# A change to a kernel

A Trainium2 kernel in Tile. Each change is traced through the code before it is run; then its result is given, and at the end why.

## The inputs

From the reference program:

~~~python
D_MODEL = 1024
BATCH = 1
SEQ = 256
DEPTH = 1
D_PLE = 256
M_HEADS = 4
M_QK = 128
M_V = 256
M_WIDTH = M_HEADS * M_V
M_CHUNK = 64
CONV_W = 4
A_HEADS = 8
A_DH = 64
A_WIDTH = A_HEADS * A_DH
IDX_HEADS = 8
IDX_DH = 64
TOPK_MAX = 256
Q_BLOCK = 128
REL_BUCKETS = 32
REL_MAX_DIST = 128
D_MIX = M_WIDTH + A_WIDTH
EPS = 1e-6
PROJ_SIZES = [
    M_HEADS * M_QK,
    M_HEADS * M_QK,
    M_WIDTH,
    M_WIDTH,
    M_WIDTH,
    2 * M_HEADS,
    A_WIDTH,
    A_WIDTH,
    A_WIDTH,
    A_WIDTH,
    IDX_HEADS * IDX_DH,
    IDX_DH,
    IDX_HEADS,
]
PROJ_TOTAL = int(sum(PROJ_SIZES))
SPLIT_POINTS = [int(v) for v in np.cumsum(PROJ_SIZES)[:-1]]
DEPTH_2 = 2
N_MIXERS = 4
GATHER_CHUNK = 16
MAX_POS_OFFSET = 4096
MLA_HEADS = 8
MLA_NOPE = 128
MLA_ROPE = 64
MLA_V = 128
MLA_Q_RANK = 256
MLA_KV_RANK = 256
ROPE_BASE = 10000.0
MOBA_HEADS = 8
MOBA_HD = 128
MOBA_BLOCK = 256
MOBA_TOPK = 3
NSA_HEADS = 8
NSA_GROUPS = 2
NSA_HD = 128
NSA_CMP_LEN = 32
NSA_CMP_STRIDE = 16
def setup_inputs(seed=0):
    out = dict(first_inputs(seed))
    for name, value in second_inputs(seed + 1).items():
        if name != "x":
            out[name + "_2"] = value
    return out
def setup_inputs(seed=0):
    import zlib
    import numpy as np
    out = dict(_drawn_inputs(seed))
    spreads = {}
    factors = {'ffn_conv_b_2': 8.0, 'mla_q_norm_2': 8.0, 'mla_kv_norm_2': 8.0}
    for name, (base, spread) in spreads.items():
        noise = np.random.default_rng([zlib.crc32(name.encode()), seed]).standard_normal(out[name].shape)
        drawn = base * np.exp(spread * noise) if base else spread * noise
        out[name] = __import__('jax').numpy.asarray(drawn.astype(out[name].dtype))
    for name, factor in factors.items():
        out[name] = (out[name] * factor).astype(out[name].dtype)
    return out
~~~

## The kernel

This version passes the check below. Parts that the changes do not touch are left out, as marked.

~~~python
import math
from contextlib import ExitStack, nullcontext
import numpy as np
import concourse.bass as bass
import concourse.tile as tile
from concourse import mybir
F32 = mybir.dt.float32
F32R = mybir.dt.float32r
I32 = mybir.dt.int32
AF = mybir.ActivationFunctionType
ALU = mybir.AluOpType
AX = mybir.AxisListType
PSUM = bass.MemoryType.PSUM
DRAM = bass.MemoryType.DRAM
P = 128
S = 256
D = 1024
KD = D // P
F = 2816
NF = F // P
BIG = 1.0e30
EPS = 1e-6
LN_EPS = 1e-5
ALPHA = 4.0 ** 0.25
MAGIC = 0x5F3759DF
N512 = (slice(0, 512), slice(512, 1024))
NW, NR = 4, 6
PS_BUFS = {"A": 4, "M": 3, "V": 1}
def blk(ap):
    return ap.rearrange("p (b c) -> p b c", b=2)
def rev(ap):
    return blk(ap)[:, :, ::-1]
class G:
    def __init__(self, ctx, tc, a):
        self.tc, self.nc, self.a = tc, tc.nc, a
        pool = lambda n, **kw: ctx.enter_context(tc.tile_pool(name=n, bufs=1, **kw))
        self.cp = pool("cp")
        self.sp = pool("stream")
        self.rp = pool("res")
        self.pp = pool("pp", space=PSUM)
        self.dp = pool("dp", space=DRAM)
        self.modrow = {}
        self.pending, self.marks = None, []
        self.queue, self.early, self.have = [], [], set()
    def ps(self, name, tag):
        return self.pp.tile([P, 512], F32, tag=tag, bufs=PS_BUFS[tag], name="ps_" + name)
    def t1(self, name, dt=F32):
        return self.wk.tile([P, S], dt, tag="t1", bufs=18, name=name)
    def t3(self, name, dt=F32):
        return self.wk.tile([P, 3 * P], dt, tag="t3", bufs=8, name=name)
    def b2(self, name, dt=F32):
        return self.wk.tile([P, 512], dt, tag="b2", bufs=8, name=name)
    def b4(self, name):
        return self.wk.tile([P, D], F32, tag="b4", bufs=2, name=name)
    def col(self, n, name):
        return self.rp.tile([P, n], F32, tag=f"col{n}", bufs=16, name=name)
    def xt(self, name):
        return self.rp.tile([P, D], F32, tag="xt", bufs=2, name=name)
    def b4r(self, name):
        return self.wk.tile([P, D], F32, tag="row", bufs=3, name=name)
    def row(self, src, name):
        t = self.b4r("row_" + name)
        self.nc.sync.dma_start(t, src.to_broadcast([P, D]))
        return t
    def quad(self, name, dt=F32R):
        t = self.rp.tile([P, 4, S], dt, tag="xq", bufs=8, name=name)
        return [t[:, k, :] for k in range(4)]
    def xs(self, name):
        h, l = (sum((self.quad(f"{name}{p}{i}") for i in range(2)), []) for p in "hl")
        return list(zip(h, l))
    def bg(self, n=1):
        while self.queue and (n or self.queue[0][1] is None):
            load, mm, fin = self.queue.pop(0)
            if mm is None:
                fin()
                continue
            mm(self.early.pop(0) if self.early else load())
            n -= 1
    def fetch(self, n):
        while n and self.queue and self.queue[0][1] is None:
            self.queue.pop(0)[2]()
        units = [q for q in self.queue if q[1] is not None]
        for load, _, _ in units[len(self.early):n]:
            self.early.append(load())
    def units(self, n):
        for _ in range(n):
            if self.queue and self.queue[0][1] is not None:
                load, mm, _ = self.queue.pop(0)
                mm(self.early.pop(0) if self.early else load())
    def bg_to(self, i, m):
        while (i, m) not in self.have:
            self.bg()
    def flush(self):
        todo, self.pending = self.pending, None
        if todo is not None:
            todo()
    def after_marks(self, ctx):
        for ins in self.marks:
            ctx.enter_context(self.tc.issue_after(ins.ins))
    def raw(self, name):
        return self.sp.tile([P, 2 * D], F32, tag="raw", bufs=NR, name="raw_" + name)
    def wload(self, w, k0, nk, c0, n, name):
        raw = self.raw(name)
        rv = raw[:, 0:nk * n].rearrange("p (k c) -> p k c", k=nk)
        self.nc.sync.dma_start(rv, w[k0 * P:(k0 + nk) * P, c0:c0 + n].rearrange("(k p) c -> p k c", p=P))
        return rv
    def split(self, src, name, spare=False):
        shape = src.shape[1:]
        n = int(np.prod(shape))
        if spare:
            t = self.sp.tile([P, 2 * D], F32R, tag="raw", bufs=NR, name="ws_" + name)
            hv, lv = t[:, 0:n], t[:, D:D + n]
        else:
            h, l = (self.sp.tile([P, D], F32R, tag=t, bufs=NW, name=f"{t}_{name}") for t in ("wh", "wl"))
            hv, lv = h[:, 0:n], l[:, 0:n]
        if len(shape) == 2:
            hv, lv = (t.rearrange("p (a b) -> p a b", a=shape[0]) for t in (hv, lv))
        self.nc.scalar.copy(hv, src)
        self.nc.vector.tensor_tensor(lv, src, hv.bitcast(F32), op=ALU.subtract)
        return hv, lv
    def hilo(self, src, name, to=None):
        h, l = to or (self.t1(name + "h", F32R), self.t1(name + "l", F32R))
        self.nc.scalar.copy(h, src)
        self.nc.vector.tensor_tensor(l, src, h.bitcast(F32), op=ALU.subtract)
        return h, l
    def mm3(self, ps, wh, wl, xh, xl, start, stop, chk=False):
        T = self.nc.tensor
        T.matmul(ps, wh, xh, start=start, stop=False, skip_group_check=chk)
        T.matmul(ps, wh, xl, start=False, stop=False, skip_group_check=chk)
        T.matmul(ps, wl, xh, start=False, stop=stop, skip_group_check=chk)
    def mm3t(self, ps, xh, xl, wh, wl, start, stop):
        T = self.nc.tensor
        T.matmul(ps, xh, wh, start=start, stop=False)
        T.matmul(ps, xh, wl, start=False, stop=False)
        return T.matmul(ps, xl, wh, start=False, stop=stop)
    def proj(self, w, c0, n, x, name, tag="M", korder=None):
        K = len(x)
        ks = korder or list(range(K))
        per = 2 if K <= 8 else 1
        parts = [ks[0:4], ks[4:12]] if K > 8 else [ks]
        for c in range(0, n, per):
            rv = self.wload(w, 0, K, c0 + c * P, per * P, f"{name}{c}")
            for j in range(per):
                ps = self.ps(f"{name}{c + j}", tag)
                for kk in parts:
                    wh, wl = self.split(rv[:, kk[0]:kk[0] + len(kk), j * P:(j + 1) * P], f"{name}{c + j}_{kk[0]}")
                    for i, k in enumerate(kk):
                        self.mm3(ps[:, 0:S], wh[:, i], wl[:, i], *x[k], k == ks[0], k == ks[-1])
                yield c + j, ps[:, 0:S]
    def proj_tok(self, w, c0, n, x, out, name, tick):
        K = len(x)
        for c in range(0, n, 512):
            pst = [self.ps(f"{name}{c}_{tb}", "M") for tb in range(2)]
            for k4 in range(0, K, 4):
                rv = self.wload(w, k4, 4, c0 + c, 512, f"{name}{c}_{k4}")
                for k2 in range(0, 4, 2):
                    wh, wl = self.split(rv[:, k2:k2 + 2, :], f"{name}{c}_{k4}_{k2}")
                    for kk in range(2):
                        k = k4 + k2 + kk
# ... lines 160 to 163 left out
            for tb in range(2):
                self.nc.scalar.copy(out[tb][:, c:c + 512], pst[tb])
    def halves(self, load, ks, x, acc, width, name, ends, done=None, fill=0):
        ws = {}
        for i, k in enumerate(ks):
# ... lines 169 to 189 left out
        if done is not None:
            self.pending = lambda: done(1)
    def tokens(self, w, x, groups, acc, done, name, c0=0, width=None, fill=0):
        width = width or N512
        load = self.loader(w, c0, width[-1].stop, name)
        for ks in groups:
            end = (done, fill) if ks is groups[-1] else ()
            self.halves(load, ks, x, acc, width, name, (groups[0][0], groups[-1][-1]), *end)
    def loader(self, w, c0, n, name):
        got = {}
        def load(k):
            if k not in got:
                k0 = k - k % 2
                rv = self.wload(w, k0, 2, c0, n, f"{name}{k0}")
                got[k0], got[k0 + 1] = rv[:, 0, :], rv[:, 1, :]
            return got[k]
        return load
    def pair(self, name, tag="A"):
        got = {}
        def acc(tb, n, w=512):
            if (tb, n) not in got:
                got[tb, n] = self.ps(f"{name}{tb}{n}", tag)
            return got[tb, n][:, 0:w]
        return acc
    def rsqrt(self, v, name, out=None):
        V = self.nc.vector
# ... lines 216 to 220 left out
        for _ in range(3):
# ... lines 222 to 226 left out
    def softmax(self, lg, pr, ps, mb, scale, name):
        V = self.nc.vector
        c = self.col(2, "sm" + name)
        V.tensor_tensor_reduce(lg, ps, mb, -scale, 3.0e38, op0=ALU.add, op1=ALU.min, accum_out=c[:, 0:1])
        self.nc.scalar.activation(pr, lg, AF.Exp, bias=c[:, 0:1], scale=-1.0, accum_out=c[:, 1:2])
        r = self.col(1, "smr" + name)
        V.reciprocal(r, c[:, 1:2])
        V.tensor_scalar(pr, pr, r, None, op0=ALU.mult)
    def colsum(self, ps, q, src, c, start, stop):
        self.nc.tensor.matmul(ps[32 * q:32 * q + 32, c:c + S], self.ones[:, 0:32], src, start=start, stop=stop,
                              skip_group_check=True, tile_position=(0, 32 * q))
    def transposed(self, src, name, tag="M"):
        out = []
        for q in range(2):
            ps = self.ps(f"{name}{q}", tag)
            for j in range(4):
                k = 4 * q + j
                self.nc.tensor.transpose(ps[:, j * P:(j + 1) * P], src[:, k * P:(k + 1) * P], self.ident)
            out.append(ps)
        return out
    def feed(self, src, tbs, ks, scale, shift, x, name):
        A, V = self.nc.scalar, self.nc.vector
        n = P * len(tbs)
        per = 512 // n
        for i, k in enumerate(ks):
            if i % per == 0:
                ps = self.ps(f"{name}{tbs[0]}{k}", "M")
                for j in range(per):
                    for e, tb in enumerate(tbs):
                        kk = ks[i + j] * P
                        self.nc.tensor.transpose(ps[:, j * n + e * P:j * n + (e + 1) * P], src[tb][:, kk:kk + P], self.ident)
            t = slice(tbs[0] * P, tbs[0] * P + n)
            tt = self.wk.tile([P, S], F32, tag="ft", bufs=2, name=f"{name}f{tbs[0]}{k}")[:, 0:n]
# ... lines 260 to 263 left out
    def mask(self, name, fill, base, cm, step, cmp=ALU.is_ge, pool=None):
        t = (pool or self.cp).tile([P, P], F32, tag=name, name=name)
        self.nc.gpsimd.memset(t, 0.0)
        self.nc.gpsimd.affine_select(t, t, [[step, P]], cmp, fill, base=base, channel_multiplier=cm)
        return t
    def columns(self, parts, name, tag):
        nc = self.nc
        n = sum(r.shape[0] for r in parts)
        t = self.wk.tile([P, P], F32, tag="rows", bufs=3, name="rows" + name)
# ... lines 273 to 276 left out
        ps = self.ps("cols" + name, tag)
        nc.tensor.transpose(ps[:, 0:n], t[0:n, :], self.ident[0:n, 0:n])
        c = self.cp.tile([P, n], F32, tag="cols" + name, name="cols" + name)
        nc.vector.tensor_copy(c, ps[:, 0:n])
        return c
def vec(ap, s):
    return ap.rearrange(s, p=P)
def setup_first(g):
    nc, a = g.nc, g.a
    g.ident = g.mask("ident", 1.0, 0, 1, -1, cmp=ALU.not_equal)
    g.ones = g.cp.tile([P, P], F32, tag="ones", name="ones")
    nc.gpsimd.memset(g.ones, 1.0)
    g.norm_in = g.columns([vec(a["norm_in"][0], "(k p) -> k p")], "n", "M")
def setup_block1(g):
    nc, a, wk = g.nc, g.a, g.wk
    c = g.columns([vec(a["m_norm"][0], "(k p) -> k p"), vec(a["norm_final"], "(k p) -> k p"),
                   vec(a["conv_w"][0], "j (k p) -> (j k) p")], "0", "A")
    g.m_norm, g.norm_final = c[:, 0:8], c[:, 8:16]
    g.conv_w = c[:, 16:48].rearrange("p (j k) -> p j k", j=4)
    g.anti = g.mask("anti", 1.0, -(P - 1), 1, 1, cmp=ALU.not_equal, pool=wk)
    g.rmask = g.mask("rmask", -BIG, P - 1, -1, -1, pool=wk)
    g.gbias = wk.tile([16, 1], F32, tag="gbias", name="gbias")
    nc.gpsimd.memset(g.gbias, 0.0)
    nc.sync.dma_start(g.gbias[8:16, :], a["b_gate"][0].rearrange("(k o) -> k o", o=1))
    g.sel4 = wk.tile([4, 4, P], F32, tag="sel4", name="sel4")
    nc.vector.tensor_copy(g.sel4, g.ident[0:4, 0:4].unsqueeze(2).to_broadcast([4, 4, P]))
    g.zero4 = g.t1("zero4")[0:4]
    nc.gpsimd.memset(g.zero4, 0.0)
    oh = g.t3("oh")[0:32]
    rb = wk.tile([32, 8], F32, tag="rb", name="rb")
    nc.sync.dma_start(oh, a["buckets"])
    nc.sync.dma_start(rb, a["rel_bias"])
    ps = g.ps("relb", "A")
    nc.tensor.matmul(ps[0:8, 0:384], rb, oh, start=True, stop=True)
    row = g.t3("relrow")[0:8]
    nc.vector.tensor_copy(row, ps[0:8, 0:384])
    scr = g.dp.tile([8, 384], F32, tag="relscr", name="relscr")
    nc.gpsimd.dma_start(scr, row)
    g.relb = []
    for e in range(2):
        t = g.b4r(f"relb{e}").rearrange("p (h s) -> p h s", h=4)
        nc.gpsimd.dma_start(t, bass.AP(scr.tensor, scr.offset + 4 * e * 384, [[1, P], [384, 4], [1, S]]))
        g.relb += [t[:, h, :] for h in range(4)]
def setup_block2(g):
    nc, a, cp = g.nc, g.a, g.cp
    V, A = nc.vector, nc.scalar
    c1 = g.columns([vec(a["ln_g_2"], "i j (k p) -> (i j k) p"), vec(a["ln_b_2"], "i j (k p) -> (i j k) p"),
                    vec(a["mla_q_norm_2"][0], "(k p) -> k p"), vec(a["mla_kv_norm_2"][0], "(k p) -> k p"),
                    vec(a["c_2"][0], "(k p) -> k p")], "1", "A")
    g.ln_g = c1[:, 0:32].rearrange("p (i j k) -> p i j k", i=2, j=2)
    g.ln_b = c1[:, 32:64].rearrange("p (i j k) -> p i j k", i=2, j=2)
    g.lat_norm = c1[:, 64:68]
    cc = c1[:, 68:76]
    g.ffc, g.ffb = [], []
    for i in range(2):
        c2 = g.columns([vec(a["ffn_conv_w_2"][i], "j (k p) -> (j k) p"), vec(a["ffn_conv_b_2"][i], "(k p) -> k p")], f"2{i}", "A")
        g.ffc.append(c2[:, 0:66].rearrange("p (j k) -> p j k", j=3))
        g.ffb.append(c2[:, 66:88])
    th = g.col(8, "cth")
    A.activation(th, cc, AF.Tanh, scale=0.5)
    V.scalar_tensor_tensor(th, th, 1.0, cc, op0=ALU.add, op1=ALU.mult)
    g.crep = cp.tile([P, KD, 32], F32, tag="crep", name="crep")
    V.tensor_copy(g.crep, th.unsqueeze(2).to_broadcast([P, KD, 32]))
def rope_tables(g):
    nc, a, cp = g.nc, g.a, g.cp
    V, A, G_ = nc.vector, nc.scalar, nc.gpsimd
    pi32 = g.t1("pos_i", I32)
    nc.sync.dma_start(pi32, a["positions_2"].to_broadcast([P, S]))
    posb = g.t1("posb")
    g.tc.keep_in_program_order(V.tensor_copy(posb, pi32))
    invf = cp.tile([P, 1], F32, tag="invf", name="invf")
    nc.sync.dma_start(invf, a["inv_freq"])
    ang = g.t1("ang")
    V.tensor_scalar(ang, posb, invf, None, op0=ALU.mult)
    g.trig = []
    c1 = 6.28125
    c2 = float(np.float32(np.round((2 * math.pi - c1) * 2.0 ** 19) / 2.0 ** 19))
    c3 = float(np.float32(2 * math.pi - c1 - c2))
    for name, turn, add in (("cos", 0.25, math.pi / 2), ("sin", 0.0, 0.0)):
        ki = g.t1("rk" + name, I32)
        V.tensor_scalar(ki, ang, 1.0 / (2 * math.pi), turn, op0=ALU.mult, op1=ALU.add)
        kf = g.t1("rf" + name)
        V.tensor_copy(kf, ki)
        r = g.t1("rr" + name)
        V.scalar_tensor_tensor(r, kf, -c1, ang, op0=ALU.mult, op1=ALU.add)
        V.scalar_tensor_tensor(r, kf, -c2, r, op0=ALU.mult, op1=ALU.add)
        V.scalar_tensor_tensor(r, kf, -c3, r, op0=ALU.mult, op1=ALU.add)
        if add:
            V.tensor_scalar(r, r, add, None, op0=ALU.add)
        V.tensor_scalar(r, r, -3.1415925, 3.1415925, op0=ALU.max, op1=ALU.min)
        t = cp.tile([P, S], F32, tag=name, name=name)
        A.activation(t, r, AF.Sin)
        g.trig.append(t)
    g.perm = cp.tile([P, P], F32, tag="perm", name="perm")
    pv = g.perm.rearrange("p (b h j) -> p b h j", b=2, h=2)
    G_.memset(g.perm, 0.0)
    G_.affine_select(pv[:, :, 0, :], pv[:, :, 0, :], [[-64, 2], [-1, 32]], ALU.not_equal, -1.0, base=-32, channel_multiplier=1)
    G_.affine_select(pv[:, :, 1, :], pv[:, :, 1, :], [[-64, 2], [-1, 32]], ALU.not_equal, 1.0, base=0, channel_multiplier=1)
    g.cm2 = cp.tile([P, S], F32, tag="cm2", name="cm2")
    G_.memset(g.cm2, 0.0)
    G_.affine_select(g.cm2[:, P:S], g.cm2[:, P:S], [[-1, P]], ALU.is_ge, -BIG, base=0, channel_multiplier=1)
    poc = cp.tile([P, 2], I32, tag="poc", name="poc")
    with nc.allow_non_contiguous_dma("one column of positions"):
        nc.sync.dma_start(poc, a["positions_2"][0].rearrange("(b p) -> p b", p=P))
    pocf = cp.tile([P, 2], F32, tag="pocf", name="pocf")
    g.tc.keep_in_program_order(V.tensor_copy(pocf, poc))
    g.dist = []
    for tb in range(2):
        n = (tb + 1) * P
        d = cp.tile([P, n], F32, tag=f"dist{tb}", name=f"dist{tb}")
        e = g.t1(f"de{tb}")
        V.tensor_scalar(d, posb[:, 0:n], pocf[:, tb:tb + 1], None, op0=ALU.subtract)
        V.tensor_scalar(e[:, 0:n], d, -1.0, None, op0=ALU.mult)
        V.tensor_tensor(d, d, e[:, 0:n], op=ALU.min)
        V.tensor_tensor(d, d, g.cm2[:, S - n:S], op=ALU.add)
        g.dist.append(d)
def block1(g):
    nc, a = g.nc, g.a
    V, A, T, G_ = nc.vector, nc.scalar, nc.tensor, nc.gpsimd
# ... lines 396 to 399 left out
    with g.tc.manual_schedule():
# ... lines 401 to 405 left out
        for tb in range(2):
            ss.append(g.col(2, f"ss{tb}"))
            for n in range(2):
                c = slice(512 * n, 512 * n + 512)
# ... lines 410 to 415 left out
        def halves(c, e):
            if e == 0:
                ws.append([g.sp.tile([P, D], F32R, tag=t, bufs=NW, name=f"{t}_ixq{c}") for t in ("wh", "wl")])
                A.copy(ws[c][0], raws[c].rearrange("p k c -> p (k c)"))
            else:
                V.tensor_tensor(ws[c][1], raws[c].rearrange("p k c -> p (k c)"), ws[c][0].bitcast(F32), op=ALU.subtract)
        pst = [g.ps(f"xtr{i}", "A") for i in range(4)]
# ... lines 423 to 439 left out
        def parts(k, e):
            o = pst[k // 2][:, (k % 2) * S:(k % 2 + 1) * S]
            if e == 0:
                A.mul(u[k][0], o, g.norm_in[:, k:k + 1])
            else:
                V.scalar_tensor_tensor(u[k][1], o, g.norm_in[:, k:k + 1], u[k][0].bitcast(F32), op0=ALU.mult, op1=ALU.subtract)
# ... lines 446 to 462 left out
    rv = raw[:, 0:KD * 80].rearrange("p (k c) -> p k c", k=KD)
# ... lines 464 to 481 left out
    def side():
        ps = g.ps("grow", "A")
# ... lines 484 to 486 left out
            psw = g.ps(f"iwt{tb}", "A")
# ... lines 488 to 494 left out
        V.tensor_tensor(r2, r2, fr, op=ALU.min)
        A.activation(r2, r2, AF.Exp)
        A.activation(r2, r2, AF.Ln, bias=1.0)
        V.tensor_scalar(r1, fr, 0.0, None, op0=ALU.min)
        V.tensor_tensor(r1, r1, r2, op=ALU.subtract)
        V.tensor_tensor_scan(Bc, r1, g.zero4, 0.0, op0=ALU.add, op1=ALU.add)
        V.tensor_tensor(ar, li, Bc, op=ALU.subtract)
        V.tensor_tensor_scan(Mx, ar, ar, 0.0, op0=ALU.max, op1=ALU.max)
        V.tensor_tensor(bm, Bc, Mx, op=ALU.add)
        mscr = g.dp.tile([4, S], F32, tag="mscr", name="mscr")
# ... lines 505 to 514 left out
                ps = g.ps(f"sc{tb}_{h}", "A")
# ... lines 516 to 527 left out
        ps = g.ps("gcol", "A")
# ... lines 529 to 531 left out
        gcol = g.wk.tile([P, 2, 8], F32, tag="gcol", name="gcol")
        V.tensor_copy(gcol, ps[:, 0:16].rearrange("p (b c) -> p b c", b=2))
        en = g.wk.tile([P, 2, 4], F32, tag="en", name="en")
# ... lines 535 to 555 left out
        for st in range(10):
# ... lines 557 to 559 left out
                ps = g.ps(f"lg{h}", "A")
# ... lines 561 to 572 left out
                pst = g.ps(f"ptr{h}", "A")
# ... lines 574 to 578 left out
            if 0 <= h < 8:
                lo = 64 * (h % 2)
                if h % 2 == 0:
                    hav = g.ps(f"hav{h // 2}", "A")
# ... lines 583 to 585 left out
                if h % 2 == 1:
                    t = g.t1(f"ha0{h // 2}")
                    A.copy(t, hav[:, 0:S])
                    ha0.append(t)
            yield
        while "mv" not in done:
            yield
        pws, sqs = [], []
        for st in range(5):
            h = st
            if h < 4:
                q, k = mqk[h], mqk[4 + h]
                pss = g.ps(f"ms{h}", "A")
                T.matmul(pss[:, 0:S], k[:, 0:P], q, start=True, stop=True)
                T.matmul(pss[:, S:S + P], k[:, P:S], q[:, P:S], start=True, stop=True)
                wt = g.t3(f"wt{h}")
                G_.affine_select(wt[:, 0:S], mb_[:, h, :], [[1, S]], ALU.is_ge, BIG, base=0, channel_multiplier=-1)
# ... lines 603 to 606 left out
                V.scalar_tensor_tensor(pw, pss[:, 0:3 * P], 0.25 * 128.0 ** -0.5, wt, op0=ALU.mult, op1=ALU.mult)
                pws.append(pw)
            h = st - 1
            if h >= 0:
                pw = pws[h]
                psn = g.ps(f"mn{h}", "A")
                for vv in range(2):
                    c = 256 * h + 128 * vv
                    T.matmul(psn[:, vv * S:(vv + 1) * S], mv[0][:, c:c + P], pw[:, 0:S], start=True, stop=False, skip_group_check=True)
                    T.matmul(psn[:, vv * S + P:(vv + 1) * S], mv[1][:, c:c + P], pw[:, S:S + P], start=False, stop=True, skip_group_check=True)
                sq, nm = g.b2(f"msq{h}"), g.b2(f"mnum{h}")
                A.activation(sq, psn, AF.Square)
                sqs.append(sq)
                for vv in range(2):
                    i = 2 * h + vv
                    V.tensor_scalar(nm[:, vv * S:(vv + 1) * S], psn[:, vv * S:(vv + 1) * S], g.m_norm[:, i:i + 1], None, op0=ALU.mult)
                nums.append(nm)
            yield
        pd, pq = g.ps("mden", "A"), g.ps("msq", "A")
        for h in range(4):
            g.colsum(pd, h, pws[h][:, 0:S], 0, True, False)
        for h in range(4):
            T.matmul(pd[32 * h:32 * h + 32, P:S], g.ones[:, 0:32], pws[h][:, S:S + P], start=False, stop=True, skip_group_check=True,
                     tile_position=(0, 32 * h))
        for e in range(2):
            for h in range(4):
# ... lines 633 to 637 left out
        pst = g.ps("mstT", "A")
        for e in range(4):
            T.transpose(pst[:, e * P:(e + 1) * P], stt[:, e * P:(e + 1) * P], g.ident)
        stc = pst.rearrange("p (e b h j) -> p e b h j", e=2, b=2, h=4)[:, :, :, :, 0]
        den, var = (g.wk.tile([P, 2, 4], F32, tag=n, name=n) for n in ("den", "mvar"))
        V.tensor_scalar(den, stc[:, 0], -1.0, None, op0=ALU.mult)
        V.tensor_tensor(den, stc[:, 0], den, op=ALU.max)
        V.tensor_tensor(den, den, en, op=ALU.max)
        V.scalar_tensor_tensor(den, den, EPS, den, op0=ALU.mult, op1=ALU.mult)
        V.scalar_tensor_tensor(var, stc[:, 1], 1.0 / 256.0, den, op0=ALU.mult, op1=ALU.add)
        rs = g.rsqrt(var.rearrange("p a b -> p (a b)"), "mrs")
        yield
        yield
        prt = g.ps("mrT", "A")
        for tb in range(2):
            T.transpose(prt[0:4, tb * P:(tb + 1) * P], rs[:, 4 * tb:4 * tb + 4], g.ident)
        rrow = g.t1("rrow")[0:4]
        V.tensor_scalar(rrow, prt[0:4, 0:S], 0.25, None, op0=ALU.mult)
        yield
        for h in range(4):
            pb = g.ps(f"mrb{h}", "A")
            T.matmul(pb[:, 0:S], g.sel4[:, h, :], rrow, start=True, stop=True)
            for vv in range(2):
                t = nums[h][:, vv * S:(vv + 1) * S]
                V.tensor_tensor(t, t, pb[:, 0:S], op=ALU.mult)
            if h % 2:
                yield
    iw = g.wk.tile([P, 2, 8], F32, tag="iw", name="iw")
    steps = side()
    n_tick = [0]
    def tick():
        next(steps, None)
        n_tick[0] += 1
        if n_tick[0] % 4 == 0 and (0, 0) not in g.have:
            g.bg()
    aq, ak = g.quad("aq", F32), g.quad("ak", F32)
    for i, ps in g.proj(w, 4104, 8, u, "aqk"):
        if i < 4:
            V.tensor_scalar(rev(aq[i]), blk(ps), 0.125, None, op0=ALU.mult)
        else:
            A.copy(ak[i - 4], ps)
        if i == 1:
            setup_block2(g)
# ... lines 681 to 685 left out
    for i, ps in g.proj(w, 0, 8, u, "mqk"):
        x0, y = g.t1(f"cx{i}"), g.t1(f"cv{i}")
        A.copy(x0, ps)
        A.activation(y, x0, AF.Identity, scale=cw[:, 3, i:i + 1])
        for j in (2, 1, 0):
            d = 3 - j
            V.scalar_tensor_tensor(y[:, d:S], x0[:, 0:S - d], cw[:, j, i:i + 1], y[:, d:S], op0=ALU.mult, op1=ALU.add)
        th = g.t1(f"th{i}")
        A.activation(th, y, AF.Tanh, scale=0.5)
        V.scalar_tensor_tensor(mqk[i], th, 1.0, y, op0=ALU.add, op1=ALU.mult)
        tick()
    g.proj_tok(w, 1024, 1024, u, mv, "mv", tick)
    done["mv"] = 1
    mix = [None] * 12
    for i, ps in g.proj(w, 5640, 4, u, "az"):
        th, z = g.t1(f"azt{i}"), g.t1(f"azs{i}")
        A.activation(th, ps, AF.Tanh, scale=0.5)
        V.scalar_tensor_tensor(z, th, 1.0, ps, op0=ALU.add, op1=ALU.mult)
        V.scalar_tensor_tensor(z, ha0[i], 0.5, z, op0=ALU.mult, op1=ALU.mult)
        mix[8 + i] = g.hilo(z, f"ha{i}")
        tick()
    to = []
    for i, ps in g.proj(w, 2048, 8, u, "mo"):
        to.append(g.t1(f"to{i}"))
        A.activation(to[i], ps, AF.Tanh, scale=0.5)
        tick()
    for _ in steps:
        pass
    mix[0:8] = g.xs("mix")
    for i, ps in g.proj(w, 3072, 8, u, "mz"):
        th = g.t1(f"mzt{i}")
        A.activation(th, ps, AF.Tanh, scale=0.5)
        V.scalar_tensor_tensor(th, th, 1.0, ps, op0=ALU.add, op1=ALU.mult)
        V.scalar_tensor_tensor(th, to[i], 1.0, th, op0=ALU.add, op1=ALU.mult)
        V.tensor_tensor(th, th, nums[i // 2][:, (i % 2) * S:(i % 2 + 1) * S], op=ALU.mult)
        g.hilo(th, f"hm{i}", mix[i])
        tick()
    pin = g.b2("pin").rearrange("p (b c) -> p b c", b=2)
    nc.sync.dma_start(pin, a["p"][0, 0].rearrange("(b p) c -> p b c", p=P))
    ps = g.ps("ptT", "A")
    for k in range(2):
        for tb in range(2):
            T.transpose(ps[:, k * S + tb * P:k * S + (tb + 1) * P], pin[:, tb, k * P:(k + 1) * P], g.ident)
    pT = [g.hilo(ps[:, k * S:(k + 1) * S], f"pT{k}") for k in range(2)]
    pw = [g.b4(f"pw{tb}") for tb in range(2)]
    pacc = g.pair("pw", "M")
    def pdone(tb):
        for n, c in enumerate(N512):
            A.copy(pw[tb][:, c], pacc(tb, n))
# ... lines 735 to 739 left out
    def hdone(tb):
        for n, c in enumerate(N512):
            V.tensor_tensor(xt[tb][:, c], xt[tb][:, c], wacc(tb, n), op=ALU.add)
        pst = g.transposed(xt[tb], f"hT{tb}")
        t = slice(tb * P, (tb + 1) * P)
        for k in range(KD):
            o = pst[k // 4][:, (k % 4) * P:(k % 4 + 1) * P]
            A.copy(hl[k][0][:, t], o)
            V.tensor_tensor(hl[k][1][:, t], o, hl[k][0][:, t].bitcast(F32), op=ALU.subtract)
    g.tokens(a["w_out"][0], mix, [[8, 9], [10, 11], [0, 1], [2, 3], [4, 5, 6, 7]], wacc, hdone, "wo")
    return xt, hl, pw
def gated(g, xt, hl, pw):
    nc, a = g.nc, g.a
    V, A = nc.vector, nc.scalar
# ... lines 754 to 756 left out
    g.bg_to(0, 0)
    aff = affine(g, "af0", g.norm_final, None, g.mod[0][1], g.mod[0][0])
    def done(tb):
        h, ss = xt[tb], g.col(2, f"fss{tb}")
        for n, c in enumerate(N512):
            th = g.b2(f"pgt{tb}{n}")
            A.activation(th, gacc(tb, n), AF.Tanh, scale=0.5)
            V.scalar_tensor_tensor(th, th, 1.0, pw[tb][:, c], op0=ALU.add, op1=ALU.mult)
            V.scalar_tensor_tensor(h[:, c], th, 0.5, h[:, c], op0=ALU.mult, op1=ALU.add)
            ia = A.activation(th, h[:, c], AF.Square, accum_out=ss[:, n:n + 1])
        v = g.col(1, f"fnv{tb}")
        V.tensor_tensor(v, ss[:, 0:1], ss[:, 1:2], op=ALU.add)
        V.tensor_scalar(v, v, 1.0 / D, EPS, op0=ALU.mult, op1=ALU.add)
        r = g.rsqrt(v, f"fnr{tb}")
        iv = V.tensor_scalar(h[:, 0:512], h[:, 0:512], r, None, op0=ALU.mult)
        if tb == 0:
            g.marks = [ia, iv]
        A.mul(h[:, 512:1024], h[:, 512:1024], r)
        out.emit(g, h, tb, aff)
    g.tokens(a["w_ple_gate"][0], hl, [[0, 1], [2, 3, 4, 5, 6, 7]], gacc, done, "pg", fill=2)
    out.rows = nf, None
    return out
def modulation(g):
    nc, a = g.nc, g.a
    V, T = nc.vector, nc.tensor
    g.mod = [[None] * 6, [None] * 6]
    for i in range(2):
        for m in (1, 0, 2, 4, 3, 5):
            def load(k, i=i, m=m):
                return g.wload(a["mod_w_2"][i], k, 2, D * m, D, f"mod{i}{m}{k}")
            def mm(rv, k, i=i, m=m):
                if k == 0:
                    g.mps = g.ps(f"mod{i}{m}", "V")[:, 0:S]
                for e in range(2):
                    for j in range(4):
                        T.matmul(g.mps[32 * j:32 * j + 32, :], g.crep[:, k + e, :], rv[:, e, S * j:S * j + S], start=k + e == 0,
                                 stop=k + e == KD - 1, skip_group_check=True, tile_position=(0, 32 * j))
            def fin(i=i, m=m):
                t, mb = (g.rp.tile([P, S], F32, tag=n, name=f"{n}{i}{m}") for n in ("modr", "modb"))
                src = g.a["mod_b_2"]
                nc.sync.dma_start(mb, bass.AP(src.tensor, src.offset + (6 * i + m) * D, [[S, 4], [0, 32], [1, S]]))
                V.scalar_tensor_tensor(t, g.mps, 0.5, mb, op0=ALU.mult, op1=ALU.add)
                pt = g.ps(f"modt{i}{m}", "V")
                for b in range(2):
                    T.transpose(pt[:, b * P:(b + 1) * P], t[:, b * P:(b + 1) * P], g.ident)
                c = g.cp.tile([P, KD], F32, tag=f"mod{i}{m}", name=f"mod{i}{m}")
                V.tensor_copy(c.rearrange("p (j b) -> p b j", b=2), pt[:, 0:S].rearrange("p (b j r) -> p b j r", b=2, j=4)[:, :, :, 0])
                g.mod[i][m] = c
                if m in (2, 5):
                    scr = g.dp.tile([1, D], F32, tag=f"modscr{i}{m}", name=f"modscr{i}{m}")
                    nc.sync.dma_start(scr.rearrange("o (j c) -> (o j) c", j=4), t.rearrange("(j r) c -> j r c", r=32)[:, 0, :])
                    g.modrow[i, m] = scr
                g.have.add((i, m))
            for k in range(0, KD, 2):
                g.queue.append((lambda k=k, f=load: f(k), lambda rv, k=k, f=mm: f(rv, k), None))
            g.queue.append((None, None, fin))
def affine(g, name, gain, shift, scale, offset):
    V = g.nc.vector
    s1, b1 = g.col(8, name + "s"), g.col(8, name + "b")
    V.scalar_tensor_tensor(s1, scale, 1.0, gain, op0=ALU.add, op1=ALU.mult)
    if shift is None:
        V.tensor_copy(b1, offset)
    else:
        V.scalar_tensor_tensor(b1, scale, 1.0, shift, op0=ALU.add, op1=ALU.mult)
        V.tensor_tensor(b1, b1, offset, op=ALU.add)
    return s1, b1
class Norm:
    def __init__(self, g, name, x=True, joint=False):
        self.g, self.name, self.joint = g, name, joint
        self.x = g.xs(name) if x else None
        self.r = [None, None]
    def emit(self, g, xh, tb, aff):
        self.r[tb] = xh
        lo, hi = list(range(4)), list(range(4, KD))
        if self.joint:
            todo = [((0, 1), lo + hi)] if tb else []
        else:
            todo = [((1,), lo), ((0,), hi), ((1,), hi)] if tb else [((0,), lo)]
        for tbs, ks in todo:
            g.feed(self.r, tbs, ks, *aff, self.x, self.name)
    def residual(self):
        g = self.g
        gain, shift = self.rows
        for tb in range(2):
            for n in range(2):
                t = self.r[tb][:, 512 * n:512 * n + 512]
                g.nc.gpsimd.tensor_tensor(t, t, gain[:, 512 * n:512 * n + 512], op=ALU.mult)
                if shift is not None:
                    g.nc.gpsimd.tensor_tensor(t, t, shift[:, 512 * n:512 * n + 512], op=ALU.add)
def resid_ln(g, i, j, prev, nxt, name):
    nc, a = g.nc, g.a
    V, A = nc.vector, nc.scalar
    scale = g.row(g.modrow[i, (2, 5)[j]], name + "m")
    gain, shift = (g.row(a[n][i, j:j + 1, :], name + n) for n in ("ln_g_2", "ln_b_2"))
    out = Norm(g, name, nxt is not None, j == 0)
    if nxt is not None:
        aff = affine(g, name + "a", g.ln_g[:, i, j, :], g.ln_b[:, i, j, :], *nxt)
    zs, stats = [], []
    def done(tb, acc):
        z, st = prev[tb], g.col(8, f"{name}st{tb}")
        c_ = lambda e: st[:, e:e + 1]
        with ExitStack() as ctx:
            if tb and not out.joint:
                g.after_marks(ctx)
            for n in range(2):
                c = slice(512 * n, 512 * n + 512)
                t = g.b2(f"{name}t{tb}{n}")
                V.tensor_tensor(t, acc(tb, n), scale[:, c], op=ALU.mult)
                V.scalar_tensor_tensor(z[:, c], z[:, c], ALPHA, t, op0=ALU.mult, op1=ALU.add, accum_out=c_(n))
                if n == 0:
# ... lines 867 to 870 left out
        V.tensor_tensor(d, mean, c_(4), op=ALU.add)
        V.scalar_tensor_tensor(d, d, -1.0, d, op0=ALU.mult, op1=ALU.mult)
        V.tensor_scalar(d, d, LN_EPS, None, op0=ALU.add)
        V.scalar_tensor_tensor(d, c_(2), 1.0 / D, d, op0=ALU.mult, op1=ALU.add)
        if not out.joint:
            V.scalar_tensor_tensor(v, c_(3), 1.0 / D, d, op0=ALU.mult, op1=ALU.add)
        zs.append(z)
        stats.append((mean, d, c_(3)))
        tbs = [tb]
        if out.joint:
# ... lines 881 to 920 left out
def heads(g, name, logits, bias, scale, vtok, tag, fill, n=8):
    T, A = g.nc.tensor, g.nc.scalar
    prs, pts, out = {}, {}, g.xs(name + "o")
    for st in range(n + 2):
        h = st
        if h < n:
            ps = g.ps(f"{name}lg{h}", "A")
# ... lines 928 to 936 left out
            pst = g.ps(f"{name}pt{h}", "A")
# ... lines 938 to 949 left out
def mla(g, x, ln, early):
    nc, a = g.nc, g.a
    V, A, T = nc.vector, nc.scalar, nc.tensor
# ... lines 953 to 982 left out
    acc = lambda tb, n: lacc(tb, n, (256, 320)[n])
# ... lines 984 to 986 left out
    def rope(src, name):
        ps = g.ps(name + "rp", "A")
        T.matmul(ps[:, 0:S], g.perm, src, start=True, stop=True)
        t, u = g.t1(name + "rc"), g.t1(name + "rs")
        nc.gpsimd.tensor_tensor(t, src, g.trig[0], op=ALU.mult)
        V.tensor_tensor(u, ps[:, 0:S], g.trig[1], op=ALU.mult)
        nc.gpsimd.tensor_tensor(t, t, u, op=ALU.add)
        return t
# ... lines 995 to 997 left out
    kn, qn = g.quad("kn0", F32) + g.quad("kn1", F32), g.quad("qn0", F32) + g.quad("qn1", F32)
    def units(hf):
        rv = g.wload(a["mla_w_ukv_2"][0], 0, 2, 1024 * hf, 1024, f"ukv{hf}")
        raw = g.raw(f"uq{hf}")[:, 0:2 * 768].rearrange("p (k c) -> p k c", k=2)
        for k in range(2):
            src = a["mla_w_uq_2"][0][k * P:(k + 1) * P, 768 * hf:768 * hf + 768].rearrange("p (h c) -> p h c", h=4)
            nc.sync.dma_start(raw[:, k, 0:512].rearrange("p (h c) -> p h c", h=4), src[:, :, 0:P])
            nc.sync.dma_start(raw[:, k, 512:768].rearrange("p (h c) -> p h c", h=4), src[:, :, P:192])
        with ExitStack() as ctx:
            if hf == 0:
                g.after_marks(ctx)
            ws = [g.split(rv[:, k, :], f"ukv{hf}{k}") for k in range(2)]
        wv = [[t.rearrange("p (h c) -> p h c", h=4) for t in w_] for w_ in ws]
        pv = [g.ps(f"mlv{hf}{tb}", "M") for tb in range(2)]
        for tb in range(2):
            for k in range(2):
                t = slice(tb * P, (tb + 1) * P)
                o = pv[tb].rearrange("p (h c) -> p h c", h=4)
                g.mm3t(o, ck[k][0][:, t], ck[k][1][:, t], wv[k][0][:, :, P:S], wv[k][1][:, :, P:S], k == 0, k == 1)
            A.copy(vt[tb][:, 512 * hf:512 * hf + 512], pv[tb])
            yield
        for hh in range(4):
            h = 4 * hf + hh
            ps = g.ps(f"kn{h}", "M")
            for k in range(2):
                g.mm3(ps[:, 0:S], wv[k][0][:, hh, 0:P], wv[k][1][:, hh, 0:P], *ck[k], k == 0, k == 1)
            A.copy(kn[h], ps[:, 0:S])
            yield
        with ExitStack() as ctx:
            if hf == 0:
                g.after_marks(ctx)
            wq = [g.split(raw[:, k, :], f"uq{hf}{k}") for k in range(2)]
        for pr in range(2):
            ps = g.ps(f"qr{hf}{pr}", "M")
            for k in range(2):
                h_, l_ = (t[:, 512 + P * pr:512 + P * pr + P] for t in wq[k])
                g.mm3(ps[:, 0:S], h_, l_, *cq[k], k == 0, k == 1)
            xq = g.t1(f"qrx{hf}{pr}")
            V.tensor_copy(xq, ps[:, 0:S])
            yield
            qr[2 * hf + pr] = rope(xq, f"qr{hf}{pr}")
            for e in range(2):
                hh = 2 * pr + e
                h = 4 * hf + hh
                ps = g.ps(f"qn{h}", "M")
                for k in range(2):
                    h_, l_ = (t[:, hh * P:hh * P + P] for t in wq[k])
                    g.mm3(ps[:, 0:S], h_, l_, *cq[k], k == 0, k == 1)
                V.tensor_copy(qn[h], ps[:, 0:S])
                yield
    for _ in units(0):
        pass
    later = units(1)
    def fill(st):
        for _ in range(4):
            next(later, None)
        if (0, 3) not in g.have:
            g.bg()
    def logits(h, out, tb):
        lo, n = 64 * (h % 2), (tb + 1) * P
        T.matmul(out, qn[h][:, tb * P:n], kn[h][:, 0:n], start=True, stop=False)
        T.matmul(out, qr[h // 2][lo:lo + 64, tb * P:n], kr[lo:lo + 64, 0:n], start=False, stop=True)
    o = heads(g, "mla", logits, (g.cm2[:, P:S], g.cm2), lambda h: 1.0, vt, "M", fill)
    n, done = ln()
    acc = g.pair("mlay")
    g.tokens(a["mla_w_o_2"][0], o, [[0, 1], [2, 3], [4, 5, 6, 7]], acc, lambda tb: done(tb, acc), "mlay", fill=4)
    return n
def moba(g, x, ln, early):
    nc, a = g.nc, g.a
    A, T = nc.scalar, nc.tensor
# ... lines 1068 to 1070 left out
    def vdone(tb):
        for n, c in enumerate(N512):
            A.copy(vt[tb][:, c], vacc(tb, n))
# ... lines 1074 to 1076 left out
    q, k = [], []
    def units():
        for hp in range(4):
            for m, ps in g.proj(w, 256 * hp, 2, x, f"mobaq{hp}"):
                q.append(g.t1(f"mobaq{2 * hp + m}"))
                A.mul(q[-1], ps, 128.0 ** -0.5 * 2.0 ** (2 * hp + m + 1))
                yield
            for m, ps in g.proj(w, 1024 + 256 * hp, 2, x, f"mobak{hp}"):
                k.append(g.t1(f"mobak{2 * hp + m}"))
                A.copy(k[-1], ps)
                yield
    proj = units()
    for _ in range(5):
        next(proj)
    def fill(st):
        for _ in range(2):
            next(proj, None)
        if (1, 3) not in g.have:
            g.bg()
    def logits(h, out, tb):
        n = (tb + 1) * P
        T.matmul(out, q[h][:, tb * P:n], k[h][:, 0:n], start=True, stop=True)
    o = heads(g, "moba", logits, g.dist, lambda h: 2.0 ** -(h + 1), vt, "V", fill)
    n, done = ln()
    acc = g.pair("mobay")
    g.tokens(a["moba_w_o_2"][0], o, [[0, 1], [2, 3], [4, 5, 6, 7]], acc, lambda tb: done(tb, acc), "mobay", fill=4)
    return n
def ffn(g, i, x, ln, early):
    nc, a = g.nc, g.a
    V, A = nc.vector, nc.scalar
# ... lines 1107 to 1109 left out
    def gate(n, pa):
        s = g.t1(f"fs{i}_{n}")
        A.activation(s, pa, AF.Identity, bias=cb[:, n:n + 1], scale=cw[:, 2, n:n + 1])
        V.scalar_tensor_tensor(s[:, 1:S], pa[:, 0:S - 1], cw[:, 1, n:n + 1], s[:, 1:S], op0=ALU.mult, op1=ALU.add)
        V.scalar_tensor_tensor(s[:, 2:S], pa[:, 0:S - 2], cw[:, 0, n:n + 1], s[:, 2:S], op0=ALU.mult, op1=ALU.add)
        A.activation(s, s, AF.Gelu_apprx_tanh)
        return s
    def hidden(n, e, pb):
        V.tensor_tensor(e, e, pb, op=ALU.mult)
        hid[n] = g.hilo(e, f"fo{i}_{n}", hid[n])
    g.flush()
    acc = [g.ps(f"fi{i}{n}", "A") for n in range(4)]
    for k2 in range(0, KD, 2):
        rv = g.raw(f"fi{i}_{k2}").rearrange("p (k e c) -> p k e c", k=2, e=2)
        for e in range(2):
            nc.sync.dma_start(rv[:, :, e, :], w[k2 * P:(k2 + 2) * P, e * F:e * F + 512].rearrange("(k p) c -> p k c", p=P))
        for j in range(2):
            k = k2 + j
            with ExitStack() as ctx:
                if k:
                    g.after_marks(ctx)
                wh, wl = g.split(rv[:, j].rearrange("p e c -> p (e c)"), f"fi{i}_{k}")
            for n in range(4):
                for e in range(2):
                    c = slice(512 * e + n * P, 512 * e + (n + 1) * P)
                    g.mm3(acc[n][:, e * S:(e + 1) * S], wh[:, c], wl[:, c], *x[k], k == 0 and e == 0, k == KD - 1, chk=True)
    hid[0:8] = g.xs(f"fh{i}")
    hid[8:12] = [[g.t3(f"fh{i}{n}{p}", F32R)[:, 0:S] for p in "hl"] for n in range(4)]
    hid[12:15] = [[t[:, 0:S], t[:, S:2 * S]] for t in (g.b2(f"fh{i}{n}", F32R) for n in range(3))]
    for n in range(4):
        hidden(n, gate(n, acc[n][:, 0:S]), acc[n][:, S:2 * S])
    early()
    todo = [0, 2]
    last = NF - (6, 8)[i]
    acc = g.pair(f"fy{i}")
    load = g.loader(wo, 0, D, f"fo{i}_")
    ends = 0, NF - 1
    for c in range(4, NF, 2):
        ra = g.wload(w, 0, KD, c * P, 2 * P, f"fa{i}_{c}")
        rb = g.wload(w, 0, KD, F + c * P, 2 * P, f"fb{i}_{c}")
        gs = []
        for e, rv in enumerate((ra, rb)):
            ps = g.ps(f"f{i}{e}_{c}", "M")
            for j in range(2):
                wh, wl = g.split(rv[:, :, j * P:(j + 1) * P], f"f{i}{e}_{c + j}")
                for k in range(KD):
                    g.mm3(ps[:, j * S:(j + 1) * S], wh[:, k], wl[:, k], *x[k], k == 0, k == KD - 1)
            for j in range(2):
                o = ps[:, j * S:(j + 1) * S]
                hidden(c + j, gs[j], o) if e else gs.append(gate(c + j, o))
        todo.append(c)
        g.bg()
        if c == NF - 4:
            n, done = ln()
        while todo[0] < min(c, last):
            m = todo[0]
            ks = [k for k in (m, m + 1) if k < last]
            g.halves(load, ks, hid, acc, N512, f"fo{i}_", ends)
            todo = todo[1:]
    g.halves(load, list(range(last, NF)), hid, acc, N512, f"fo{i}_", ends, lambda tb: done(tb, acc), 4 if i == 0 else 0)
    return n
def program(tc, a, out):
    with ExitStack() as ctx:
        g = G(ctx, tc, a)
        g.out = out
        g.wk = ctx.enter_context(tc.tile_pool(name="wk", bufs=1))
        h, hl, pw = block1(g)
        n = gated(g, h, hl, pw)
        for i in range(2):
            def mid(i=i, n=n):
                g.bg_to(i, 3)
                return resid_ln(g, i, 0, n.r, (g.mod[i][4], g.mod[i][3]), f"ln{i}0")
            n = (mla, moba)[i](g, n.x, mid, n.residual)
            def end(i=i, n=n):
                g.bg_to(i, 5)
                if i == 0:
                    g.bg_to(1, 0)
                return resid_ln(g, i, 1, n.r, (g.mod[1][1], g.mod[1][0]) if i == 0 else None, f"ln{i}1")
            n = ffn(g, i, n.x, end, n.residual)
        g.flush()
_INS = ["x", "p", "w_in", "b_gate", "conv_w", "w_out", "norm_in", "m_norm", "rel_bias", "w_ple", "w_ple_gate", "norm_final",
# ... lines 1191 to 1193 left out
def constants():
    d = np.maximum(255 - np.arange(384), 0)
    large = 16 + (np.log(np.maximum(d, 1).astype(np.float32) / np.float32(16)) / np.float32(math.log(8.0))
                  * np.float32(16)).astype(np.int32)
    b = np.where(d < 16, d, np.minimum(large, 31))
    f = np.power(np.float32(10000.0), -(np.arange(32, dtype=np.float32) / np.float32(32)))
    return {"buckets": (np.arange(32)[:, None] == b[None, :]).astype(np.float32),
            "inv_freq": np.tile(f, 4).reshape(P, 1).astype(np.float32)}
def kernel(**inputs):
    import concourse.bacc as bacc
    from concourse.bass_utils import run_bass_kernel_spmd
    nc = bacc.Bacc("TRN2", target_bir_lowering=False, num_devices=1)
    arrays = {f"in_{n}_dram": np.ascontiguousarray(inputs[n]) for n in _INS}
    arrays.update({f"in_{n}_dram": v for n, v in constants().items()})
    a = {n[3:-5]: nc.dram_tensor(n, v.shape, mybir.dt.from_np(v.dtype), kind="ExternalInput").ap() for n, v in arrays.items()}
    out = nc.dram_tensor("out_0_dram", (1, S, D), F32, kind="ExternalOutput").ap()
    with tile.TileContext(nc, schedule_with_timeline_sim=True) as tc:
        program(tc, a, out)
    r = run_bass_kernel_spmd(nc, [arrays], core_ids=[0])
    return r.results[0]["out_0_dram"]
~~~

## The check

Each version is built for the chip and then run in the instruction-level simulator with its race detector on. The run must end, and the outputs must be finite and agree with the reference within bounds. A version can fail by a data race, a semaphore race, a deadlock, NaN or inf, wrong values, a read of memory that it has not written, or a refusal by the build. The simulator fills memory that was never written with NaN and refuses most reads of bytes that still belong to an earlier tile. Tile gives a tile its slot at its first write; tiles of one tag take their slots in the order in which the code first writes them, while other ready work may be reordered; a deadlock over slots is found when the kernel is built.

## Change 1, to the kernel above

~~~diff
--- before.py
+++ after.py
@@ -68,24 +68,24 @@
     def xs(self, name):
         h, l = (sum((self.quad(f"{name}{p}{i}") for i in range(2)), []) for p in "hl")
         return list(zip(h, l))
-    def bg(self, n=1):
+    def bg(self, n=1, tensor=True):
         while self.queue and (n or self.queue[0][1] is None):
-            load, mm, fin = self.queue.pop(0)
+            load, mm, add, fin = self.queue.pop(0)
             if mm is None:
                 fin()
                 continue
-            mm(self.early.pop(0) if self.early else load())
+            (mm if tensor else add)(self.early.pop(0) if self.early else load())
             n -= 1
     def fetch(self, n):
         while n and self.queue and self.queue[0][1] is None:
-            self.queue.pop(0)[2]()
+            self.queue.pop(0)[3]()
         units = [q for q in self.queue if q[1] is not None]
-        for load, _, _ in units[len(self.early):n]:
+        for load, *_ in units[len(self.early):n]:
             self.early.append(load())
     def units(self, n):
         for _ in range(n):
             if self.queue and self.queue[0][1] is not None:
-                load, mm, _ = self.queue.pop(0)
+                load, mm, *_ = self.queue.pop(0)
                 mm(self.early.pop(0) if self.early else load())
     def bg_to(self, i, m):
         while (i, m) not in self.have:
@@ -298,8 +298,6 @@
     g.gbias = wk.tile([16, 1], F32, tag="gbias", name="gbias")
     nc.gpsimd.memset(g.gbias, 0.0)
     nc.sync.dma_start(g.gbias[8:16, :], a["b_gate"][0].rearrange("(k o) -> k o", o=1))
-    g.sel4 = wk.tile([4, 4, P], F32, tag="sel4", name="sel4")
-    nc.vector.tensor_copy(g.sel4, g.ident[0:4, 0:4].unsqueeze(2).to_broadcast([4, 4, P]))
     g.zero4 = g.t1("zero4")[0:4]
     nc.gpsimd.memset(g.zero4, 0.0)
     oh = g.t3("oh")[0:32]
@@ -334,9 +332,8 @@
         g.ffb.append(c2[:, 66:88])
     th = g.col(8, "cth")
     A.activation(th, cc, AF.Tanh, scale=0.5)
-    V.scalar_tensor_tensor(th, th, 1.0, cc, op0=ALU.add, op1=ALU.mult)
-    g.crep = cp.tile([P, KD, 32], F32, tag="crep", name="crep")
-    V.tensor_copy(g.crep, th.unsqueeze(2).to_broadcast([P, KD, 32]))
+    g.c = cp.tile([P, KD], F32, tag="c", name="c")
+    V.scalar_tensor_tensor(g.c, th, 1.0, cc, op0=ALU.add, op1=ALU.mult)
 def rope_tables(g):
     nc, a, cp = g.nc, g.a, g.cp
     V, A, G_ = nc.vector, nc.scalar, nc.gpsimd
@@ -656,7 +653,7 @@
         yield
         for h in range(4):
             pb = g.ps(f"mrb{h}", "A")
-            T.matmul(pb[:, 0:S], g.sel4[:, h, :], rrow, start=True, stop=True)
+            T.matmul(pb[:, 0:S], g.ident[0:4, h:h + 1].to_broadcast([4, P]), rrow, start=True, stop=True)
             for vv in range(2):
                 t = nums[h][:, vv * S:(vv + 1) * S]
                 V.tensor_tensor(t, t, pb[:, 0:S], op=ALU.mult)
@@ -784,18 +781,33 @@
         for m in (1, 0, 2, 4, 3, 5):
             def load(k, i=i, m=m):
                 return g.wload(a["mod_w_2"][i], k, 2, D * m, D, f"mod{i}{m}{k}")
-            def mm(rv, k, i=i, m=m):
-                if k == 0:
-                    g.mps = g.ps(f"mod{i}{m}", "V")[:, 0:S]
+            st = {"ps": None, "acc": None, "tensor": 0}
+            def quads(st, lhs, v, stop, i=i, m=m):
+                start = st["ps"] is None
+                if start:
+                    st["ps"] = g.ps(f"mod{i}{m}", "V")[:, 0:S]
+                for j in range(4):
+                    T.matmul(st["ps"][32 * j:32 * j + 32, :], lhs, v[:, S * j:S * j + S], start=start, stop=stop,
+                             skip_group_check=True, tile_position=(0, 32 * j))
+            def mm(rv, k, st=st, quads=quads):
                 for e in range(2):
-                    for j in range(4):
-                        T.matmul(g.mps[32 * j:32 * j + 32, :], g.crep[:, k + e, :], rv[:, e, S * j:S * j + S], start=k + e == 0,
-                                 stop=k + e == KD - 1, skip_group_check=True, tile_position=(0, 32 * j))
-            def fin(i=i, m=m):
+                    st["tensor"] += 1
+                    quads(st, g.c[:, k + e:k + e + 1].to_broadcast([P, 32]), rv[:, e], st["tensor"] == KD)
+            def add(rv, k, st=st, i=i, m=m):
+                for e in range(2):
+                    c = g.c[:, k + e:k + e + 1]
+                    if st["acc"] is None:
+                        st["acc"] = g.rp.tile([P, D], F32, tag="modacc", bufs=1, name=f"modacc{i}{m}")
+                        nc.scalar.mul(st["acc"], rv[:, e], c)
+                    else:
+                        nc.vector.scalar_tensor_tensor(st["acc"], rv[:, e], c, st["acc"], op0=ALU.mult, op1=ALU.add)
+            def fin(i=i, m=m, st=st, quads=quads):
+                if st["acc"] is not None:
+                    quads(st, g.ones[:, 0:32], st["acc"], True)
                 t, mb = (g.rp.tile([P, S], F32, tag=n, name=f"{n}{i}{m}") for n in ("modr", "modb"))
                 src = g.a["mod_b_2"]
                 nc.sync.dma_start(mb, bass.AP(src.tensor, src.offset + (6 * i + m) * D, [[S, 4], [0, 32], [1, S]]))
-                V.scalar_tensor_tensor(t, g.mps, 0.5, mb, op0=ALU.mult, op1=ALU.add)
+                V.scalar_tensor_tensor(t, st["ps"], 0.5, mb, op0=ALU.mult, op1=ALU.add)
                 pt = g.ps(f"modt{i}{m}", "V")
                 for b in range(2):
                     T.transpose(pt[:, b * P:(b + 1) * P], t[:, b * P:(b + 1) * P], g.ident)
@@ -808,8 +820,8 @@
                     g.modrow[i, m] = scr
                 g.have.add((i, m))
             for k in range(0, KD, 2):
-                g.queue.append((lambda k=k, f=load: f(k), lambda rv, k=k, f=mm: f(rv, k), None))
-            g.queue.append((None, None, fin))
+                g.queue.append((lambda k=k, f=load: f(k), lambda rv, k=k, f=mm: f(rv, k), lambda rv, k=k, f=add: f(rv, k), None))
+            g.queue.append((None, None, None, fin))
 def affine(g, name, gain, shift, scale, offset):
     V = g.nc.vector
     s1, b1 = g.col(8, name + "s"), g.col(8, name + "b")
@@ -1158,7 +1170,7 @@
                 o = ps[:, j * S:(j + 1) * S]
                 hidden(c + j, gs[j], o) if e else gs.append(gate(c + j, o))
         todo.append(c)
-        g.bg()
+        g.bg(tensor=False)
         if c == NF - 4:
             n, done = ln()
         while todo[0] < min(c, last):
~~~

### Trace

1. Hunks in order.
- `bg`, `fetch`, `units`: queue entries become four-tuples `(load, mm, add, fin)`; `bg` gains `tensor=True` to choose `mm` or `add`.
- `setup_block1`: `sel4` (wk, [4,4,128] F32) is removed.
- `setup_block2`: `crep` (cp, [128,8,32] F32) is replaced by `g.c` (cp, [128,8], tag "c").
- `side`: the `mrb` stationary becomes `g.ident[0:4, h:h + 1].to_broadcast([4, P])`.
- `modulation`: per-(i,m) dict `st`, helper `quads`, `mm` rewritten, new `add` into tile `modacc` (rp, [128,1024] F32, one slot), `fin` closes the sum with a ones matmul; PSUM tag "V".
- Queue appends: four fields.
- `ffn`: `g.bg(tensor=False)`.

2. Tuple indices. `bg` tests `queue[0][1] is None`, and field 1 is still `mm`; the closing entry is `(None, None, None, fin)`. `fetch` calls `[3]`, which is `fin`. `for load, *_` and `load, mm, *_` take four fields. No printed consumer unpacks three any more.

3. Late binding in the loops. Could one `st` serve all twelve vectors? `mm`, `add` and `fin` bind `st=st`, and `mm` and `fin` bind `quads=quads`, as defaults when defined, `quads` takes `st` as its first argument with `i=i, m=m` bound, and the lambdas bind `f=add`, `f=mm`. Each (i,m) keeps its own state. `T`, `V`, `nc` are locals of `modulation`.

4. The `mrb` broadcast. Old: `sel4[k,h,m] = ident[k,h]`. New: stationary element (k,m) = `ident[k,h]`, for four partitions and 128 columns of step 0. `out[m,s] = sum_k ident[k,h]*rrow[k,s] = rrow[h,s]`, the same value. Both operands are F32 from partition 0; dim 0 steps one row and the zero step is in the free dimension. The Trainium skill's operand page puts the partition in dim 0 and lets later dims be element steps, which this pattern respects. `ident` is written in `setup_first`.

5. `g.c`. `V.scalar_tensor_tensor(g.c, th, 1.0, cc, ...)` gives `(tanh(c/2)+1)*c`, formerly in place in `th`; the factor 0.5 remains in `fin`. `g.c[:, k + e:k + e + 1].to_broadcast([P, 32])` reproduces `crep[:, k+e, :]`. It is written in `setup_block2`, where `crep` used to be, so every use follows it. Name `c` clashes with no printed method of `G`.

6. `quads` on the tensor-only path, k = 0, 2, 4, 6. First call: `st["ps"]` is None, so `start` is True for all four j; each j writes a different quadrant of one bank (32j to 32j+31), so no `first_mm` clears another group's bits. By the Trainium skill's PSUM page the zero region is bank × written quadrants. Middle calls: `start` False, `stop` False. At k = 6, e = 1, `st["tensor"]` reaches 8 = KD, `stop` True. `fin` finds `acc` None and adds no matmul. Same result as before.

7. The `add` path, k = 0: e = 0 allocates `modacc` and writes all 1024 columns by `nc.scalar.mul(acc, rv[:, 0], c)`, with `c` a [128,1] pointer. e = 1 does `acc = rv[:,1]*c + acc` on VectorE, both tensors from partition 0 in SBUF. The other units add the remaining rows, eight terms in all. `fin` runs `quads(st, g.ones[:, 0:32], acc, True)`: the ones sum over partitions, giving `sum_p sum_k c*w` on 32 replicated rows, which is what the old eight matmuls gave. Operands are F32, so no low-precision step enters.

8. Mixed vectors. Can one vector be partly `mm`, partly `add`? Yes: `ffn` sends one unit per trip through `add`, while `units` and other `bg` calls use `mm`. Say k=0 goes by `add` and k=2,4,6 by `mm`: the first `mm` call starts the bank, `tensor` ends at 6, no stop; `fin` calls `quads` with `start` False and `stop` True, adding the `acc` share. With all units on `add`, `fin` is both start and stop. No row is counted twice, as each unit is popped once.

9. Does the single `modacc` slot deadlock? Units are queued vector by vector, with `fin` directly after a vector's four units, and `bg` runs entries in order. So the next vector's first `modacc` write is emitted after the previous `fin`, whose matmuls are the last readers. At most one is open. All waits point backwards in program order. The ScalarE write after PE reads is a tracked tile dependency.

10. Tag "V" (one bank). `st["ps"]` is first written at the same unit as before or later, down to `fin`; then `pt` takes the slot after `V.scalar_tensor_tensor(t, st["ps"], ...)`. The holding interval only shrinks, so heads with tag "V" in `moba` meet no new hold. Queue pops per trip are unchanged. The deciding lines of `heads` and `halves` are left out.

11. Raw slots. On the `add` path the raw tile is read by ScalarE and VectorE rather than PE; the loads and the reads sit at the same program place, so the order in which tiles first take the six "raw" slots is kept. The `marks` contexts do not enclose `g.bg`.

12. Space, bytes per partition, rounding small tiles to 32.
- stream: 6·8192 + 8·4096 = 81920.
- rp: xt 8192, xq 32768, col1/col2/col8 1536, modr and modb 2048 = 44544.
- wk: t1 18432, t3 12288, b2 16384, b4 8192, row 12288, ft 2048, rows 1536, anti and rmask 1024, sel4 2048, small ones 288 = 74528.
- cp: about 8896.

Before: 209888. Change: +4096 +32 −2048 −1024 = +1056, so 210944 against about 208 KiB. About 1,900 remain, less tags in omitted lines; those cannot be added up. The printed sum fits, and this stays the open margin.

13. Leftover readers. No printed line names `sel4`, `crep` or `g.mps` after the change. Omitted lines of `side` cannot be settled.

14. Weighing. No fault was found in values, order or slots. The riskiest new access is `fin` reading `modacc` after mixed units; `if st["acc"] is not None: quads(..., True)` with `start = st["ps"] is None` closes it. What remains is the narrow space margin. The forecast is a pass.

Verdict before the run: it passes the check (chance of passing: 82 in 100).

### Result

The version passed the check.

## Why change 1 passed

A near version was refused by the build:

~~~text
ValueError: I-641: Engine Pool is invalid for TensorScalarPtr instruction. Must be DVE. A scalar_tensor_tensor runs only on the Vector engine (DVE), and the compiler refuses the program. Use nc.vector.scalar_tensor_tensor
  line 672, in tick: g.bg()
  line 77, in bg: add(self.early.pop(0) if self.early else load())
  line 826, in <lambda>: g.queue.append((lambda k=k, f=load: f(k), lambda rv, k=k, f=mm: f(rv, k), lambda rv, k=k, f=add: f(rv, k), None))
  line 806, in add: nc.gpsimd.scalar_tensor_tensor(st["acc"], rv[:, e], c, st["acc"], op0=ALU.mult, op1=ALU.add)
~~~

From that version to this one (the hunks that bear on the fault; 5 others are left out):

~~~diff
--- before.py
+++ after.py
@@ -75,5 +75,5 @@
                 fin()
                 continue
-            add(self.early.pop(0) if self.early else load())
+            (mm if tensor else add)(self.early.pop(0) if self.early else load())
             n -= 1
     def fetch(self, n):
@@ -796,13 +793,13 @@
                 for e in range(2):
                     st["tensor"] += 1
-                    quads(st, g.crep[:, k + e, :], rv[:, e], st["tensor"] == KD)
+                    quads(st, g.c[:, k + e:k + e + 1].to_broadcast([P, 32]), rv[:, e], st["tensor"] == KD)
             def add(rv, k, st=st, i=i, m=m):
                 for e in range(2):
-                    c = g.crep[:, k + e, 0:1]
+                    c = g.c[:, k + e:k + e + 1]
                     if st["acc"] is None:
                         st["acc"] = g.rp.tile([P, D], F32, tag="modacc", bufs=1, name=f"modacc{i}{m}")
-                        nc.gpsimd.tensor_scalar(st["acc"], rv[:, e], c, None, op0=ALU.mult)
+                        nc.scalar.mul(st["acc"], rv[:, e], c)
                     else:
-                        nc.gpsimd.scalar_tensor_tensor(st["acc"], rv[:, e], c, st["acc"], op0=ALU.mult, op1=ALU.add)
+                        nc.vector.scalar_tensor_tensor(st["acc"], rv[:, e], c, st["acc"], op0=ALU.mult, op1=ALU.add)
             def fin(i=i, m=m, st=st, quads=quads):
                 if st["acc"] is not None:
@@ -1174,5 +1171,5 @@
                 hidden(c + j, gs[j], o) if e else gs.append(gate(c + j, o))
         todo.append(c)
-        g.bg()
+        g.bg(tensor=False)
         if c == NF - 4:
             n, done = ln()
~~~

The easiest place to break was the new elementwise sum in `add`. It needs an instruction that multiplies by a per-partition column and adds a tensor, on an engine allowed to run it. This version writes `nc.vector.scalar_tensor_tensor(st["acc"], rv[:, e], c, st["acc"], op0=ALU.mult, op1=ALU.add)`. The near version issued the same operands through `nc.gpsimd`, and the build stopped there: "Engine Pool is invalid for TensorScalarPtr instruction. Must be DVE". That rule comes from the message. `add` also moves its first product to `nc.scalar.mul(st["acc"], rv[:, e], c)`, which fits the Trainium skill's account of ACTIVATE taking a per-partition pointer scale. The refusal was raised at the `scalar_tensor_tensor` call, so it does not judge the earlier Pool `tensor_scalar`.

The near version reached `add` from `tick`, because its `bg` always called `add`. Here `(mm if tensor else add)` sends that call to `mm`, and only `g.bg(tensor=False)` in `ffn` reaches `add`. That routing alone would not cure a Pool instruction, since `ffn` would still issue it (not run).

The values stay right because `fin` adds the partial sum with `quads(st, g.ones[:, 0:32], st["acc"], True)`, and `start = st["ps"] is None` covers both mixed and all-`add` vectors.

On a chip. No chip run of this version is shown, and a pass in the simulator leaves that open.

The trace in hindsight. The forecast was right. Step 7 decided it: it put the multiply-add "on VectorE" and followed the ones matmul, and step 8 covered mixed vectors. Step 7 did not ask whether another engine would be refused, and step 14 named the read of `modacc` as the riskiest access rather than the engine. Step 12 recounts: 209888 + 1056 = 210944, which is about 1,900 below about 208 KiB. The result settles its doubt about tags in omitted lines, and step 13's doubt about leftover readers in `side`, as far as this build and run go. Steps 10 and 13 met left-out lines and said so.

To carry over. When a change moves matmul work to elementwise engines, check each new instruction against the engine it is issued on: the build refuses `scalar_tensor_tensor` on Pool and accepts it on Vector. Then check that the partial sum joins the accumulation with the right start flag on mixed paths.
